# A change to a kernel

A Trainium2 kernel in Tile. Each change is traced through the code before it is run; then its result is given, and at the end why.

## The inputs

From the reference program:

~~~python
D_MODEL = 1024
BATCH = 1
SEQ = 512
DEPTH = 2
CHUNK = 64
N_A_LAYERS = DEPTH // 2
N_B_LAYERS = DEPTH - N_A_LAYERS
MLA_HEADS = 8
Q_LORA = 384
KV_LORA = 256
NOPE_DIM = 128
ROPE_DIM = 64
V_DIM = 128
ROPE_THETA = 10000.0
Q_BLOCK = 128
B_HEADS = 16
B_HEAD_DIM = 64
LEFT_CHUNKS = 8
BAND = (LEFT_CHUNKS + 1) * CHUNK
MAX_REL = 256
REL_TABLE = MAX_REL + CHUNK
D_FF = -(-8 * D_MODEL // (3 * 256)) * 256
EPS = 1e-6
DEPTH_2 = 1
N_HEADS = 8
HEAD_DIM = 64
N_KV_GROUPS = 2
HEADS_PER_GROUP = N_HEADS // N_KV_GROUPS
ATTN_WIDTH = N_HEADS * HEAD_DIM
KV_WIDTH = N_KV_GROUPS * HEAD_DIM
CMP_BLOCK = 32
CMP_STRIDE = 16
CMP_HIDDEN = 128
SEL_BLOCK = 64
SEL_TOP = 16
WINDOW = 512
Q_CHUNK = 64
FORCE_BONUS = 1.0e4
NEG_INF = -1.0e30
CONV_CH = 512
CONV_WIDTH = 31
FFN_DIM = 2816
FFN_CONV_WIDTH = 3
NORM_EPS = 1e-6
IN_SIZES = (ATTN_WIDTH, KV_WIDTH, KV_WIDTH, KV_WIDTH, KV_WIDTH, KV_WIDTH, KV_WIDTH,
            3 * N_HEADS, 2 * CONV_CH, 2 * D_MODEL)
N_IN = sum(IN_SIZES)
def setup_inputs(seed=0):
    out = dict(first_inputs(seed))
    for name, value in second_inputs(seed + 1).items():
        if name != "x":
            out[name + "_2"] = value
    return out
def setup_inputs(seed=0):
    import zlib
    import numpy as np
    out = dict(_drawn_inputs(seed))
    spreads = {}
    factors = {'norm1_g_2': 4.783,
     'cmp_pe_k_2': 8.0,
     'cmp_pe_v_2': 7.585,
     'cmp_k_w1_2': 5.377,
     'cmp_k_w2_2': 5.47,
     'conv_dw_b_2': 8.0,
     'conv_ln_g_2': 5.845,
     'conv_ln_b_2': 22.098,
     'norm2_g_2': 2.827,
     'ffn_dw_b_2': 7.447}
    for name, (base, spread) in spreads.items():
        noise = np.random.default_rng([zlib.crc32(name.encode()), seed]).standard_normal(out[name].shape)
        drawn = base * np.exp(spread * noise) if base else spread * noise
        out[name] = __import__('jax').numpy.asarray(drawn.astype(out[name].dtype))
    for name, factor in factors.items():
        out[name] = (out[name] * factor).astype(out[name].dtype)
    return out
~~~

## The kernel

This version passes the check below.

~~~python
import math
from contextlib import ExitStack
import concourse.bass as bass
import concourse.tile as tile
from concourse import mybir
from concourse.masks import make_identity
F32 = mybir.dt.float32
F32R = mybir.dt.float32r
I32 = mybir.dt.int32
AF = mybir.ActivationFunctionType
ALU = mybir.AluOpType
AX = mybir.AxisListType
PSUM = bass.MemoryType.PSUM
P = 128
S = 512
D = 1024
NT = S // P
NK = D // P
FF = 2816
NF = FF // P
EPS = 1e-6
NEG = -1.0e30
MLA_H, Q_LORA, KV_LORA, NOPE, ROPE, VD = 8, 384, 256, 128, 64, 128
B_H, HD = 16, 64
N_H, G, J = 8, 2, 4
NCMP = 32
CONV_CH, CONV_W = 512, 31
PAD = CONV_W - 1
class Net:
    def __init__(self, ctx, tc, A, out):
        self.tc, self.nc, self.A, self.out = tc, tc.nc, A, out
        pool = lambda name, **k: ctx.enter_context(tc.tile_pool(name=name, **k))
        self.const = pool("const", bufs=1)
        self.wp = pool("wp", bufs=1)
        self.xp = pool("xp", bufs=1)
        self.scrp = pool("scrp", bufs=1)
        self.smallp = pool("smallp", bufs=8)
        self.psp = pool("psp", bufs=1, space=PSUM)
        self.n = 0
        nc = self.nc
        self.ident = self.const.tile([P, P], F32, name="ident")
        make_identity(nc, self.ident)
        self.nhalf = self.const.tile([P, 1], F32, name="nhalf")
        nc.gpsimd.memset(self.nhalf, -0.5)
        self.X = [self.xp.tile([P, D], F32, name=f"X{t}") for t in range(NT)]
        self.xH = self.xL = None
    def nm(self, s):
        self.n += 1
        return f"{s}_{self.n}"
    def ps(self, tag):
        bufs = {"a": 3, "s": 2, "t": 2, "o": 1}[tag]
        return self.psp.tile([P, 512], F32, tag=tag, bufs=bufs, name=self.nm("ps" + tag))
    def scr(self, cols=512, dtype=F32):
        return self.scrp.tile([P, 512], dtype, tag="scr", bufs=6, name=self.nm("scr"))[:, :cols]
    def small(self, cols=1):
        return self.smallp.tile([P, 4], F32, tag="sm", bufs=24, name=self.nm("sm"))[:, :cols]
    def gain(self, src, cols=D):
        t = self.scrp.tile([P, D], F32, tag="gain", bufs=2, name=self.nm("gain"))
        self.nc.sync.dma_start(t[:, :cols], src.to_broadcast([P, cols]))
        return t
    def split(self, H, L, src, scale=None):
        if scale is not None:
            self.nc.scalar.activation(H, src, AF.Copy, scale=scale)
            self.nc.vector.scalar_tensor_tensor(L, src, scale, H.bitcast(F32), op0=ALU.mult, op1=ALU.subtract)
            return
        self.nc.scalar.copy(H, src)
        self.nc.vector.tensor_sub(L, src, H.bitcast(F32))
    def wload(self, src, shape, gains=None):
        nc = self.nc
        a, b = shape
        n = a * b
        raw = self.wp.tile([P, 1024], F32, tag="raw", bufs=2, name=self.nm("raw"))
        H = self.wp.tile([P, 1024], F32R, tag="wH", bufs=5, name=self.nm("wH"))
        L = self.wp.tile([P, 1024], F32R, tag="wL", bufs=5, name=self.nm("wL"))
        view = lambda t: t[:, :n].rearrange("p (a b) -> p a b", a=a)
        raw3, H3, L3 = view(raw), view(H), view(L)
        nc.sync.dma_start(raw3, src)
        if gains is None:
            self.split(H[:, :n], L[:, :n], raw[:, :n])
        else:
            for i in range(a):
                g = gains[:, i:i + 1]
                nc.scalar.activation(H3[:, i], raw3[:, i], AF.Copy, scale=g)
                nc.vector.scalar_tensor_tensor(
                    L3[:, i], raw3[:, i], g, H3[:, i].bitcast(F32), op0=ALU.mult, op1=ALU.subtract)
        return H3, L3
    def mm3(self, ps, sH, sL, mH, mL, first, last):
        nc = self.nc
        nc.tensor.matmul(ps, sH, mH, start=first, stop=False)
        nc.tensor.matmul(ps, sH, mL, start=False, stop=False)
        nc.tensor.matmul(ps, sL, mH, start=False, stop=last)
    def projT(self, items, nk, xH, xL, segs=((0, S),)):
        for lo, hi in segs:
            for ps, wH, wL in items:
                for k in range(nk):
                    self.mm3(ps[:, lo:hi], wH(k), wL(k), xH(k)[:, lo:hi], xL(k)[:, lo:hi], k == 0, k == nk - 1)
    def rstd(self, ms, more=0.0):
        r = self.small()
        self.nc.gpsimd.tensor_scalar(r, ms, more, EPS, op0=ALU.add, op1=ALU.add)
        self.nc.gpsimd.tensor_tensor(r, r, self.nhalf, op=ALU.pow)
        return r
    def new_xT(self):
        self.xH = self.xp.tile([P, NK, S], F32R, tag="xH", name=self.nm("xH"))
        self.xL = self.xp.tile([P, NK, S], F32R, tag="xL", name=self.nm("xL"))
    def xh(self, k):
        return self.xH[:, k]
    def xl(self, k):
        return self.xL[:, k]
    def prenorm(self, t, g):
        nc = self.nc
        tok = slice(t * P, (t + 1) * P)
        ms = self.small(2)
        for h in range(2):
            nc.scalar.activation(self.scr(), self.X[t][:, h * 512:(h + 1) * 512], AF.Square,
                                 scale=1.0 / 32, accum_out=ms[:, h:h + 1])
        r = self.rstd(ms[:, 0:1], ms[:, 1:2])
        for h in range(2):
            xn = self.scr()
            xs = self.X[t][:, h * 512:(h + 1) * 512]
            if g is None:
                nc.vector.tensor_scalar(xn, xs, r, None, op0=ALU.mult)
            else:
                nc.vector.scalar_tensor_tensor(xn, xs, r, g[:, h * 512:(h + 1) * 512], op0=ALU.mult, op1=ALU.mult)
            ps = self.ps("s")
            for k in range(4):
                nc.tensor.transpose(ps[:, k * P:(k + 1) * P], xn[:, k * P:(k + 1) * P], self.ident)
            ps4 = ps.rearrange("p (k c) -> p k c", k=4)
            self.split(self.xH[:, 4 * h:4 * h + 4, tok], self.xL[:, 4 * h:4 * h + 4, tok], ps4)
    def down(self, nk, sH, sL, src, on_half, on_done):
        nch = nk // 2
        tail = 3
        acc = [[self.ps(x) for x in ("s", "s", "t", "o")], None]
        def block(h, c, H, L, t):
            tok = slice(t * P, (t + 1) * P)
            for i in range(2):
                k = 2 * c + i
                ps = acc[h][t]
                self.nc.tensor.matmul(ps, sH(k)[:, tok], H[:, i], start=k == 0, stop=False)
                self.nc.tensor.matmul(ps, sH(k)[:, tok], L[:, i], start=False, stop=False)
                self.nc.tensor.matmul(ps, sL(k)[:, tok], H[:, i], start=False, stop=k == nk - 1)
        for c in range(nch):
            w = self.wload(src(0, c), (2, 512))
            for t in range(NT):
                block(0, c, *w, t)
        for t in range(NT):
            on_half(t, acc[0][t])
        acc[1] = [self.ps(x) for x in ("a", "a", "a", "t")]
        for c in range(nch - tail):
            w = self.wload(src(1, c), (2, 512))
            for t in range(NT):
                block(1, c, *w, t)
        ws = [self.wload(src(1, c), (2, 512)) for c in range(nch - tail, nch)]
        for t in range(NT):
            for i, w in enumerate(ws):
                block(1, nch - tail + i, *w, t)
            on_done(t, acc[0][t], acc[1][t])
    def down_norm(self, nk, sH, sL, src, post_g, then):
        nc = self.nc
        ms = [self.small(2) for t in range(NT)]
        post_g = self.gain(post_g)
        then = then()
        def sq(t, ps, i):
            nc.scalar.activation(self.scr(), ps, AF.Square, scale=1.0 / 32, accum_out=ms[t][:, i:i + 1])
        def done(t, p0, p1):
            sq(t, p1, 1)
            r = self.rstd(ms[t][:, 0:1], ms[t][:, 1:2])
            for h, ps in enumerate((p0, p1)):
                c = slice(h * 512, (h + 1) * 512)
                y = self.scr()
                nc.vector.scalar_tensor_tensor(y, ps, r, post_g[:, c], op0=ALU.mult, op1=ALU.mult)
                nc.gpsimd.tensor_tensor(self.X[t][:, c], self.X[t][:, c], y, op=ALU.add)
            then(t)
        self.down(nk, sH, sL, src, lambda t, ps: sq(t, ps, 0), done)
    def down_add(self, nk, sH, sL, src, then):
        nc = self.nc
        then = then()
        def half(t, ps, h=0):
            c = slice(h * 512, (h + 1) * 512)
            nc.vector.tensor_add(self.X[t][:, c], self.X[t][:, c], ps)
        def done(t, p0, p1):
            half(t, p1, 1)
            then(t)
        self.down(nk, sH, sL, src, half, done)
    def ffn(self, wa, wb, wd, fin, conv=None):
        nc = self.nc
        with self.tc.tile_pool(name=self.nm("ffn"), bufs=1) as fp:
            fH = fp.tile([P, NF, S], F32R, name=self.nm("fH"))
            fL = fp.tile([P, NF, S], F32R, name=self.nm("fL"))
            def finish(f, pa, pb):
                if conv is None:
                    s = self.scr()
                    nc.scalar.activation(s, pa, AF.Silu)
                    o = self.scr()
                    nc.vector.tensor_mul(o, s, pb)
                else:
                    us = []
                    for ps, c in ((pa, f), (pb, NF + f)):
                        u = self.scr()
                        nc.scalar.activation(u, ps, AF.Identity, scale=conv[:, c, 2:3], bias=conv[:, c, 3:4])
                        for d in (1, 2):
                            nc.vector.scalar_tensor_tensor(
                                u[:, d:], ps[:, :S - d], conv[:, c, 2 - d:3 - d], u[:, d:], op0=ALU.mult, op1=ALU.add)
                        us.append(u)
                    nc.scalar.activation(us[0], us[0], AF.Silu)
                    o = us[0]
                    nc.vector.tensor_mul(o, us[0], us[1])
                self.split(fH[:, f], fL[:, f], o)
            f = 0
            while f < NF:
                n = 2 if f == 0 else 1
                items, segs = [], ((0, 256), (256, 512)) if f == 0 else ((0, S),)
                for g in range(f, f + n):
                    for w in (wa, wb):
                        H, L = self.wload(w(g), (NK, P))
                        items.append((self.ps("t" if len(items) == 3 else "a"),
                                      lambda k, H=H: H[:, k], lambda k, L=L: L[:, k]))
                self.projT(items, NK, self.xh, self.xl, segs)
                for g in range(n):
                    finish(f + g, items[2 * g][0], items[2 * g + 1][0])
                f += n
            fin(NF, lambda k: fH[:, k], lambda k: fL[:, k], wd)
    def softmax_pv(self, ap, scores, bias, gate, pv, first, last):
        nc = self.nc
        mn, sm, rc = self.small(NT), self.small(NT), self.small(NT)
        s = []
        for i in range(NT):
            n = (i + 1) * P
            c = slice(i, i + 1)
            ps = self.ps("s")[:, :n]
            scores(i, ps)
            si = ap.tile([P, n], F32, tag=f"s{i}", bufs=2, name=self.nm("s"))
            nc.vector.tensor_tensor_reduce(si, ps, bias[:, S - n:], op0=ALU.add, op1=ALU.min, scale=1.0,
                                           scalar=-NEG, accum_out=mn[:, c])
            nc.scalar.activation(si, si, AF.Exp, scale=-1.0, bias=mn[:, c], accum_out=sm[:, c])
            nc.vector.reciprocal(rc[:, c], sm[:, c])
            if gate is None:
                nc.vector.tensor_scalar(si, si, rc[:, c], None, op0=ALU.mult)
            elif i == NT - 1:
                nc.vector.tensor_mul(rc[:, c], rc[:, c], gate(i))
                nc.scalar.activation(si, si, AF.Copy, scale=rc[:, c])
            else:
                nc.vector.tensor_scalar(si, si, rc[:, c], gate(i), op0=ALU.mult, op1=ALU.mult)
            s.append(si)
        for j in range(NT):
            n = S - j * P
            pt = self.ps("t")[:, :n]
            for i in range(j, NT):
                nc.tensor.transpose(pt[:, (i - j) * P:(i - j + 1) * P], s[i][:, j * P:(j + 1) * P], self.ident)
            pH = ap.tile([P, n], F32R, tag=f"pH{j}", name=self.nm("pH"))
            pL = ap.tile([P, n], F32R, tag=f"pL{j}", name=self.nm("pL"))
            self.split(pH, pL, pt)
            pv(j, pH, pL, j * P, first and j == 0, last and j == NT - 1)
    def stack_q(self, ap, ps, half, scale=1.0, bufs=4):
        nc = self.nc
        q = ap.tile([P, S], F32R, tag="qs", bufs=bufs, name=self.nm("qs"))
        r = slice(64 * half, 64 * half + 64)
        o = slice(64 - 64 * half, 128 - 64 * half)
        nc.scalar.activation(q[r], ps[r], AF.Copy, scale=scale)
        nc.vector.scalar_tensor_tensor(q[o], ps[r], scale, q[r].bitcast(F32), op0=ALU.mult, op1=ALU.subtract)
        return q
    def stack_k(self, ap, ps, half, bufs, dma=True):
        nc = self.nc
        kA = ap.tile([P, S], F32R, tag="kA", bufs=bufs, name=self.nm("kA"))
        kB = ap.tile([P, S], F32R, tag="kB", bufs=bufs, name=self.nm("kB"))
        r = slice(64 * half, 64 * half + 64)
        o = slice(64 - 64 * half, 128 - 64 * half)
        nc.scalar.copy(kA[r], ps[r])
        nc.vector.tensor_sub(kB[r], ps[r], kA[r].bitcast(F32))
        if dma:
            nc.gpsimd.dma_start(kA[o], kA[r])
            nc.gpsimd.dma_start(kB[o], kB[r])
        else:
            nc.scalar.copy(kA[o], ps[r])
            nc.vector.tensor_sub(kB[o], ps[r], kA[r].bitcast(F32))
        return kA, kB
    def scores64(self, q, kA, kB):
        nc = self.nc
        def f(i, ps):
            n = (i + 1) * P
            qi = q[:, i * P:(i + 1) * P]
            nc.tensor.matmul(ps, qi, kA[:, :n], start=True, stop=False)
            nc.tensor.matmul(ps, qi, kB[:, :n], start=False, stop=True)
        return f
    def pv64(self, po, v):
        nc = self.nc
        def f(j, pH, pL, lo, first, last):
            nc.tensor.matmul(po[:, lo:], v(j), pH, start=first, stop=False)
            nc.tensor.matmul(po[:, lo:], v(j), pL, start=False, stop=last)
        return f
    def merge64(self, po, o, half):
        nc = self.nc
        r = slice(64 * half, 64 * half + 64)
        x = slice(64 - 64 * half, 128 - 64 * half)
        nc.scalar.copy(o[r], po[x])
        return nc.vector.tensor_add(o[r], o[r], po[r])
    def rope_tables(self, ap):
        nc, A = self.nc, self.A
        n = NT * 32
        pos_i = ap.tile([P, NT], I32, name="pos_i")
        nc.sync.dma_start(pos_i, A["positions"])
        pos = ap.tile([P, NT], F32, name="pos")
        nc.vector.tensor_copy(pos, pos_i)
        inv = ap.tile([P, 32], F32, name="inv")
        nc.sync.dma_start(inv, A["inv_freq"].to_broadcast([P, 32]))
        ang = self.scr(n)
        for t in range(NT):
            nc.vector.tensor_scalar(ang[:, t * 32:(t + 1) * 32], inv, pos[:, t:t + 1], None, op0=ALU.mult)
        MAGIC = 12582912.0
        INV2PI = 1.0 / (2.0 * math.pi)
        C = (6.28125, 0.0019340515136718750, 2.0 * math.pi - 6.28125 - 0.0019340515136718750)
        res = []
        for name, quarter in (("cos", 0.25), ("sin", 0.0)):
            k = self.scr(n)
            r = ap.tile([P, n], F32, name="r" + name)
            nc.vector.tensor_scalar(k, ang, INV2PI, quarter, op0=ALU.mult, op1=ALU.add)
            nc.vector.tensor_scalar(k, k, MAGIC, None, op0=ALU.add)
            nc.vector.tensor_scalar(k, k, MAGIC, None, op0=ALU.subtract)
            nc.vector.scalar_tensor_tensor(r, k, -C[0], ang, op0=ALU.mult, op1=ALU.add)
            for c in C[1:]:
                nc.vector.scalar_tensor_tensor(r, k, -c, r, op0=ALU.mult, op1=ALU.add)
            if quarter:
                nc.vector.tensor_scalar(r, r, math.pi / 2, None, op0=ALU.add)
            nc.vector.tensor_scalar(r, r, -3.1415925, 3.1415925, op0=ALU.max, op1=ALU.min)
            nc.scalar.activation(r, r, AF.Sin)
            res.append(r.rearrange("p (t f) -> p t f", t=NT))
        return res
    def rope(self, dst, src, cos, sin, h):
        nc = self.nc
        bc = lambda a: a.unsqueeze(1).to_broadcast([P, h, 32])
        t1, t2 = src[:, :, 0:32], src[:, :, 32:64]
        m = self.scr(2 * h * 32).rearrange("p (s h f) -> p s h f", s=2, h=h)
        nc.vector.tensor_mul(dst[:, :, 0:32], t1, bc(cos))
        nc.vector.tensor_mul(dst[:, :, 32:64], t2, bc(cos))
        nc.vector.tensor_mul(m[:, 0], t2, bc(sin))
        nc.vector.tensor_mul(m[:, 1], t1, bc(sin))
        nc.vector.tensor_sub(dst[:, :, 0:32], dst[:, :, 0:32], m[:, 0])
        nc.vector.tensor_add(dst[:, :, 32:64], dst[:, :, 32:64], m[:, 1])
    def mla(self, post_g, then):
        nc, A = self.nc, self.A
        scale = -(NOPE + ROPE) ** -0.5
        with self.tc.tile_pool(name="mla", bufs=1) as ap:
            cos, sin = self.rope_tables(ap)
            gqkv = self.gain(A["mla_g"], Q_LORA + KV_LORA)
            mask = self.scrp.tile([P, D], F32, tag="gain", bufs=2, name="cmask")[:, :S]
            nc.gpsimd.memset(mask, 0.0)
            nc.gpsimd.memset(mask[0:64, S - 64:], -NEG)
            NC = 6
            cH = ap.tile([P, NC, S], F32R, name="cH")
            cL = ap.tile([P, NC, S], F32R, name="cL")
            w1 = [self.wload(A["mla_wa1"][c], (2, 512)) for c in range(4)]
            pa = []
            for t in range(NT):
                tok = slice(t * P, (t + 1) * P)
                p = self.ps("aaao"[t])
                for k in range(NK):
                    H, L = w1[k // 2]
                    self.mm3(p, self.xh(k)[:, tok], self.xl(k)[:, tok], H[:, k % 2], L[:, k % 2], k == 0, k == NK - 1)
                pa.append(p)
            w2 = [self.wload(A["mla_wa2"][c], (4, 192)) for c in range(2)]
            for t in range(NT):
                tok = slice(t * P, (t + 1) * P)
                p1, p2 = pa[t], self.ps("s")
                for k in range(NK):
                    H, L = w2[k // 4]
                    self.mm3(p2[:, :192], self.xh(k)[:, tok], self.xl(k)[:, tok], H[:, k % 4], L[:, k % 4],
                             k == 0, k == NK - 1)
                ms = self.small(4)
                j = self.scr()
                nc.scalar.activation(j[:, :384], p1[:, :384], AF.Square, scale=Q_LORA ** -0.5, accum_out=ms[:, 0:1])
                nc.scalar.activation(j[:, 384:512], p1[:, 384:], AF.Square, scale=1 / 16, accum_out=ms[:, 1:2])
                nc.scalar.activation(j[:, 0:128], p2[:, :128], AF.Square, scale=1 / 16, accum_out=ms[:, 2:3])
                rq, rk = self.rstd(ms[:, 0:1]), self.rstd(ms[:, 1:2], ms[:, 2:3])
                n1, n2 = self.scr(), self.scr(256)
                nc.vector.scalar_tensor_tensor(n1[:, :384], p1[:, :384], rq, gqkv[:, :384], op0=ALU.mult, op1=ALU.mult)
                nc.vector.scalar_tensor_tensor(n1[:, 384:], p1[:, 384:], rk, gqkv[:, 384:512], op0=ALU.mult, op1=ALU.mult)
                nc.vector.scalar_tensor_tensor(n2[:, :128], p2[:, :128], rk, gqkv[:, 512:640], op0=ALU.mult, op1=ALU.mult)
                kr = n2[:, 128:].rearrange("p (h f) -> p h f", h=2)
                self.rope(kr[:, 0:1], p2[:, 128:192].unsqueeze(1), cos[:, t], sin[:, t], 1)
                nc.vector.tensor_copy(kr[:, 1:2], kr[:, 0:1])
                for n, src, lo in ((4, n1, 0), (2, n2, 4)):
                    ps = self.ps("t")
                    for b in range(n):
                        nc.tensor.transpose(ps[:, b * P:(b + 1) * P], src[:, b * P:(b + 1) * P], self.ident)
                    self.split(cH[:, lo:lo + n, tok], cL[:, lo:lo + n, tok],
                               ps[:, :n * P].rearrange("p (b c) -> p b c", b=n))
            kA, kB = cH[:, 5], cL[:, 5]
            qr = ap.tile([P, MLA_H, S], F32R, name="qr")
            wr = [self.wload(A["mla_wqr"][:, 0:2], (2, 512)), self.wload(A["mla_wqr"][:, 2:3], (1, 512))]
            for t in range(NT):
                tok = slice(t * P, (t + 1) * P)
                p = self.ps("a")
                for k in range(3):
                    H, L = wr[k // 2]
                    self.mm3(p, cH[:, k, tok], cL[:, k, tok], H[:, k % 2], L[:, k % 2], k == 0, k == 2)
                rot = self.scr()
                self.rope(rot.rearrange("p (h f) -> p h f", h=8), p.rearrange("p (h f) -> p h f", h=8),
                          cos[:, t], sin[:, t], 8)
                ps = self.ps("t")
                for b in range(4):
                    nc.tensor.transpose(ps[:, b * P:(b + 1) * P], rot[:, b * P:(b + 1) * P], self.ident)
                ps4 = ps.rearrange("p (b c) -> p b c", b=4)
                for half in range(2):
                    r = slice(64 * half, 64 * half + 64)
                    o = slice(64 - 64 * half, 128 - 64 * half)
                    nc.scalar.activation(qr[r, half::2, tok], ps4[r], AF.Copy, scale=scale)
                    nc.vector.scalar_tensor_tensor(qr[o, half::2, tok], ps4[r], scale,
                                                   qr[r, half::2, tok].bitcast(F32), op0=ALU.mult, op1=ALU.subtract)
            self.new_xT()
            oH, oL = self.xH, self.xL
            for hp in range(MLA_H // 2):
                wq = self.wload(A["mla_wqn"][hp], (3, 256))
                wkv = self.wload(A["mla_wkv"][hp], (2, 512))
                qn, kn = [], []
                for e in range(2):
                    for w, nk, base, off, lst, tag in ((wq, 3, 0, e * 128, qn, "qn"), (wkv, 2, 3, e * 256, kn, "kn")):
                        p = self.ps("a")
                        self.projT([(p, lambda k: w[0][:, k, off:off + P], lambda k: w[1][:, k, off:off + P])], nk,
                                   lambda k: cH[:, base + k], lambda k: cL[:, base + k])
                        H = ap.tile([P, S], F32R, tag=tag + "H", bufs=2, name=self.nm(tag))
                        L = ap.tile([P, S], F32R, tag=tag + "L", bufs=2, name=self.nm(tag))
                        self.split(H, L, p, scale if lst is qn else None)
                        lst.append((H, L))
                v = [[ap.tile([P, NT, P], F32R, tag=tag, bufs=3, name=self.nm(tag)) for tag in ("vH", "vL")]
                     for e in range(2)]
                wv = [x.rearrange("p k (h c) -> p k h c", h=2)[:, :, :, 128:] for x in wkv]
                for t2 in range(2):
                    p = self.ps("a")
                    for t in (2 * t2, 2 * t2 + 1):
                        tok = slice(t * P, (t + 1) * P)
                        pp = p[:, (t % 2) * 256:(t % 2) * 256 + 256].rearrange("p (h c) -> p h c", h=2)
                        for k in range(2):
                            self.mm3(pp, cH[:, 3 + k, tok], cL[:, 3 + k, tok], wv[0][:, k], wv[1][:, k], k == 0, k == 1)
                    for e in range(2):
                        self.split(v[e][0][:, 2 * t2:2 * t2 + 2], v[e][1][:, 2 * t2:2 * t2 + 2],
                                   p.rearrange("p (t c) -> p t c", t=2)[:, :, e * 128:(e + 1) * 128])
                for e in range(2):
                    h = 2 * hp + e
                    vH, vL = v[e]
                    (qH, qL), (kH, kL) = qn[e], kn[e]
                    def scores(i, ps):
                        n, q = (i + 1) * P, slice(i * P, (i + 1) * P)
                        nc.tensor.matmul(ps, qr[:, h, q], kA[:, :n], start=True, stop=False)
                        nc.tensor.matmul(ps, qr[:, h, q], kB[:, :n], start=False, stop=False)
                        self.mm3(ps, qH[:, q], qL[:, q], kH[:, :n], kL[:, :n], False, True)
                    po = self.ps("o")
                    def pv(j, pH, pL, lo, first, last):
                        self.mm3(po[:, lo:], vH[:, j], vL[:, j], pH, pL, first, last)
                    self.softmax_pv(ap, scores, mask, None, pv, True, True)
                    self.split(oH[:, h], oL[:, h], po)
            self.new_xT()
            self.down_norm(MLA_H, lambda k: oH[:, k], lambda k: oL[:, k], lambda h, c: A["mla_wo"][h, c], post_g, then)
    def chunked(self, post_g, then):
        nc, A = self.nc, self.A
        with self.tc.tile_pool(name="chk", bufs=1) as ap:
            gk = ap.tile([P, NK], F32, name="gk")
            gq = ap.tile([P, NK], F32, name="gq")
            nc.sync.dma_start(gk, A["kv_src_g"])
            nc.sync.dma_start(gq, A["pre1_g"])
            oH = ap.tile([P, NK, S], F32R, name="o1H")
            oL = ap.tile([P, NK, S], F32R, name="o1L")
            for hq in range(B_H // 4):
                def load2(src, g):
                    w = [self.wload(src[hq, c], (4, 256), g[:, 4 * c:4 * c + 4]) for c in range(2)]
                    return (lambda k: w[k // 4][0][:, k % 4]), (lambda k: w[k // 4][1][:, k % 4])
                segs = ((0, 256), (256, 512)) if hq == 0 else ((0, S),)
                qk = []
                for src, g in ((A["wq1"], gq), (A["wk1"], gk)):
                    H, L = load2(src, g)
                    items = [(self.ps("a"), lambda k, e=e: H(k)[:, e * P:(e + 1) * P],
                              lambda k, e=e: L(k)[:, e * P:(e + 1) * P]) for e in range(2)]
                    self.projT(items, NK, self.xh, self.xl, segs)
                    if g is gq:
                        qk.append([self.stack_q(ap, items[e // 2][0], e % 2, -0.125) for e in range(4)])
                    else:
                        qk.append([self.stack_k(ap, items[e // 2][0], e % 2, 4) for e in range(4)])
                H, L = load2(A["wv1"], gk)
                v = ap.tile([P, NT, 4, P], F32R, tag="v", bufs=1, name=self.nm("v"))
                for t in range(NT):
                    tok = slice(t * P, (t + 1) * P)
                    p = self.ps("a")[:, :256]
                    for k in range(NK):
                        self.mm3(p, self.xh(k)[:, tok], self.xl(k)[:, tok], H(k), L(k), k == 0, k == NK - 1)
                    self.split(v[:, t, :, 0:64], v[:, t, :, 64:128], p.rearrange("p (h c) -> p h c", h=4))
                for e in range(4):
                    h = 4 * hq + e
                    bias = ap.tile([P, S], F32, tag="bias", bufs=2, name=self.nm("bias"))
                    nc.sync.dma_start(bias, A["rel"][h])
                    nc.scalar.activation(bias, bias, AF.Copy, scale=-1.0)
                    nc.gpsimd.memset(bias[0:64, S - 64:], -NEG)
                    po = self.ps("o")
                    self.softmax_pv(ap, self.scores64(qk[0][e], *qk[1][e]), bias, None,
                                    self.pv64(po, lambda j, e=e: v[:, j, e]), True, True)
                    if e % 2 == 0:
                        o = self.scr()
                    self.merge64(po, o, e % 2)
                    if e % 2:
                        self.split(oH[:, h // 2], oL[:, h // 2], o)
            self.new_xT()
            self.down_norm(NK, lambda k: oH[:, k], lambda k: oL[:, k], lambda h, c: A["wo1"][h, c], post_g, then)
    def compress(self, cp, st, w1s):
        nc = self.nc
        w1 = cp.tile([P, 16, P], F32, tag="w1", bufs=1, name=self.nm("w1"))
        nc.sync.dma_start(w1, w1s)
        ph = self.ps("s")
        for l in range(16):
            nc.tensor.matmul(ph[:, :96].rearrange("p (g n) -> p g n", g=G + 1), w1[:, l],
                             st[:, :, 2 * l:2 * l + 16 * 31 + 1:16], start=l == 0, stop=l == 15)
        b = self.small()
        nc.vector.tensor_copy(b, ph[:, 64:65])
        hid = cp.tile([P, 64], F32, tag="hid", bufs=2, name=self.nm("hid"))
        nc.scalar.activation(hid, ph[:, :64], AF.Gelu_apprx_tanh, bias=b)
        return hid
    def nsa_block(self, then):
        nc, A = self.nc, self.A
        with ExitStack() as es:
            op = es.enter_context(self.tc.tile_pool(name="nsa_o", bufs=1))
            o2 = [op.tile([P, S], F32, name=f"o2_{c}") for c in range(4)]
            cw = op.tile([P, 4, CONV_W + 3], F32, name="cw")
            z2 = op.tile([P, 4, S], F32, name="z2")
            zs = [op.tile([P, PAD + S], F32, tag="z", bufs=4, name=f"z{c}") for c in range(4)]
            att = ExitStack()
            ap = att.enter_context(self.tc.tile_pool(name="nsa", bufs=1))
            def tproj(c, segs=((0, S),)):
                w = self.wload(A["win_t"][c], (NK, P))
                p = self.ps("a")
                self.projT([(p, lambda k: w[0][:, k], lambda k: w[1][:, k])], NK, self.xh, self.xl, segs)
                return p
            TQ, TKC, TVC, TKS, TU, TGM = 0, 4, 5, 6, 7, 15
            dist = ap.tile([P, S], F32, name="dist")
            nc.gpsimd.iota(dist, pattern=[[1, S]], base=-384, channel_multiplier=-1,
                           allow_small_or_imprecise_dtypes=True)
            nc.gpsimd.affine_select(dist, dist, pattern=[[-1, S]], compare_op=ALU.is_ge, fill=NEG,
                                    base=384, channel_multiplier=1)
            distc = ap.tile([P, NT, NCMP], F32, name="distc")
            nc.gpsimd.iota(distc, pattern=[[-P, NT], [16, NCMP]], base=31, channel_multiplier=-1,
                           allow_small_or_imprecise_dtypes=True)
            nc.gpsimd.affine_select(distc, distc, pattern=[[P, NT], [-16, NCMP]], compare_op=ALU.is_ge, fill=NEG,
                                    base=-31, channel_multiplier=1)
            valid = ap.tile([P, NT], F32, name="valid")
            nc.gpsimd.memset(valid, 1.0)
            nc.gpsimd.affine_select(valid, valid, pattern=[[P, NT]], compare_op=ALU.is_ge, fill=0.0,
                                    base=-31, channel_multiplier=1)
            quad = ap.tile([P, J], F32, name="quad")
            nc.gpsimd.memset(quad, 0.0)
            for j in range(J):
                nc.gpsimd.memset(quad[32 * j:32 * j + 32, j:j + 1], 1.0)
            def glu(c):
                pa, pg = tproj(TU + c), tproj(TU + 4 + c)
                sg = self.scr()
                nc.scalar.activation(sg, pg, AF.Sigmoid)
                nc.gpsimd.memset(zs[c][:, :PAD], 0.0)
                nc.vector.tensor_mul(zs[c][:, PAD:], sg, pa)
            def conv(c):
                nc.vector.tensor_scalar(z2[:, c], zs[c][:, 0:S], cw[:, c, 0:1], cw[:, c, CONV_W:CONV_W + 1],
                                        op0=ALU.mult, op1=ALU.add)
                for w in range(1, CONV_W):
                    nc.vector.scalar_tensor_tensor(z2[:, c], zs[c][:, w:w + S], cw[:, c, w:w + 1], z2[:, c],
                                                   op0=ALU.mult, op1=ALU.add)
            kcd = ap.tile([P, G * NCMP], F32, name="kcd")
            vcp = ap.tile([P, G, J, P], F32R, name="vcp")
            nc.sync.dma_start(cw, A["conv_w"])
            with self.tc.tile_pool(name="cmp", bufs=1) as cp:
                sts = []
                first = ((0, 256), (256, 512))
                ws = [self.wload(A["win_t"][c], (NK, P)) for c in (TKC, TVC)]
                ps2 = [self.ps("a"), self.ps("a")]
                self.projT([(ps2[i], lambda k, w=w: w[0][:, k], lambda k, w=w: w[1][:, k]) for i, w in enumerate(ws)],
                           NK, self.xh, self.xl, first)
                for i in range(2):
                    st = cp.tile([P, G + 1, 528], F32, name=self.nm("st"))
                    nc.gpsimd.memset(st[:, :G, 511:], 0.0)
                    nc.gpsimd.memset(st[:, G], 0.0)
                    nc.sync.dma_start(st[:, G, 0:32:2], A[("cmp_pe_k", "cmp_pe_v")[i]])
                    for g in range(G):
                        src = ps2[i][64 * g:64 * g + 64]
                        nc.vector.tensor_copy(st[0:64, g, 0:512], src)
                        nc.scalar.copy(st[64:128, g, 0:511], src[:, 1:])
                    sts.append(st)
                glu(0)
                w2k = cp.tile([P, P], F32, name="w2k")
                for e in range(2):
                    nc.sync.dma_start(w2k[:, 64 * e:64 * e + 64], A["cmp_k_w2"])
                w2v = cp.tile([P, 64], F32, name="w2v")
                nc.sync.dma_start(w2v, A["cmp_v_w2"])
                hk = self.compress(cp, sts[0], A["cmp_k_w1"])
                hv = self.compress(cp, sts[1], A["cmp_v_w1"])
                p = self.ps("s")
                nc.tensor.matmul(p[:, :64], w2k, hk, start=True, stop=True)
                nc.vector.tensor_copy(kcd, p[:, :64])
                for g in range(G):
                    h4 = self.scr(P)
                    nc.vector.tensor_copy(h4.rearrange("p (j n) -> p j n", j=J),
                                          hv[:, g * 32:(g + 1) * 32].unsqueeze(1).to_broadcast([P, J, NCMP]))
                    p = self.ps("s")
                    nc.tensor.matmul(p[:, :64], h4, w2v, start=True, stop=True)
                    vq = self.scr(J * 64).rearrange("p (j c) -> p j c", j=J)
                    nc.vector.tensor_tensor(vq, p[:, :64].unsqueeze(1).to_broadcast([P, J, 64]),
                                            quad.unsqueeze(2).to_broadcast([P, J, 64]), op=ALU.mult)
                    self.split(vcp[:, g, :, 0:64], vcp[:, g, :, 64:128], vq)
            gates = ap.tile([P, NT, 24], F32, name="gates")
            vS = ap.tile([P, NT, G, P], F32R, name="vS")
            vW = ap.tile([P, NT, G, P], F32R, name="vW")
            wn = [self.wload(A["win_n"][c], (2, 408)) for c in range(4)]
            pkw = self.ps("s")
            for t in range(NT):
                tok = slice(t * P, (t + 1) * P)
                p = self.ps("a")
                for k in range(NK):
                    H, L = wn[k // 2]
                    self.mm3(p[:, :408], self.xh(k)[:, tok], self.xl(k)[:, tok], H[:, k % 2], L[:, k % 2],
                             k == 0, k == NK - 1)
                kw = self.scr(P)
                nc.vector.tensor_copy(kw, p[:, 128:256])
                nc.tensor.transpose(pkw[:, tok], kw, self.ident)
                for dst, lo in ((vS, 0), (vW, 256)):
                    self.split(dst[:, t, :, 0:64], dst[:, t, :, 64:128],
                               p[:, lo:lo + 128].rearrange("p (g c) -> p g c", g=G))
                nc.scalar.activation(gates[:, t], p[:, 384:408], AF.Sigmoid)
            kw_t = ap.tile([P, S], F32, name="kw_t")
            nc.vector.tensor_copy(kw_t, pkw)
            ks_t = ap.tile([P, S], F32, name="ks_t")
            nc.scalar.copy(ks_t, tproj(TKS))
            conv(0)
            with self.tc.tile_pool(name="att2", bufs=1) as tp:
                for g in range(G):
                    kS, kW = self.stack_k(tp, ks_t, g, 2, False), self.stack_k(tp, kw_t, g, 2, False)
                    q = []
                    pc = self.ps("s")
                    for pr in range(2):
                        p = tproj(TQ + 2 * g + pr)
                        for e in range(2):
                            q.append(self.stack_q(tp, p, e, -0.125))
                    for j in range(J):
                        for i in range(NT):
                            c = (i * J + j) * NCMP
                            nc.tensor.matmul(pc[:, c:c + NCMP], q[j][:, i * P:(i + 1) * P].bitcast(F32),
                                             kcd[:, g * NCMP:(g + 1) * NCMP], start=True, stop=True)
                    sc = self.scr()
                    sc4 = sc.rearrange("p (i j n) -> p i j n", i=NT, j=J)
                    pc4 = pc.rearrange("p (i j n) -> p i j n", i=NT, j=J)
                    for j in range(J):
                        nc.vector.scalar_tensor_tensor(sc4[:, :, j], distc, 2.0 ** -(4 * g + j + 1), pc4[:, :, j],
                                                       op0=ALU.mult, op1=ALU.subtract)
                    s16 = sc.rearrange("p (r n) -> p r n", n=NCMP)
                    mx = tp.tile([P, 16], F32, tag="mxc", bufs=2, name=self.nm("mxc"))
                    sm = tp.tile([P, 16], F32, tag="smc", bufs=2, name=self.nm("smc"))
                    bc = lambda a: a.unsqueeze(2).to_broadcast([P, 16, NCMP])
                    nc.vector.tensor_reduce(mx, s16, axis=AX.X, op=ALU.max)
                    nc.vector.tensor_sub(s16, s16, bc(mx))
                    nc.scalar.activation(sc, sc, AF.Exp)
                    nc.vector.tensor_reduce(sm, s16, axis=AX.X, op=ALU.add)
                    nc.vector.reciprocal(sm, sm)
                    sm4 = sm.rearrange("p (i j) -> p i j", i=NT)
                    nc.vector.tensor_mul(sm4, sm4, gates[:, :, 12 * g:12 * g + 12:3])
                    nc.vector.tensor_mul(sm4, sm4, valid.unsqueeze(2).to_broadcast([P, NT, J]))
                    nc.vector.tensor_mul(s16, s16, bc(sm))
                    pt = self.ps("t")
                    for i in range(NT):
                        nc.tensor.transpose(pt[:, i * P:(i + 1) * P], sc[:, i * P:(i + 1) * P], self.ident)
                    pcH, pcL = self.scr(dtype=F32R), self.scr(dtype=F32R)
                    self.split(pcH, pcL, pt)
                    for j in range(J):
                        h = 4 * g + j
                        alibi = tp.tile([P, S], F32, tag="alibi", bufs=2, name=self.nm("alibi"))
                        nc.scalar.activation(alibi, dist, AF.Copy, scale=-2.0 ** -(h + 1))
                        po = self.ps("o")
                        for n in range(2):
                            nc.tensor.matmul(po, vcp[:, g, j], (pcH, pcL)[n], start=n == 0, stop=False)
                        for br, kk, v in ((1, kS, vS), (2, kW, vW)):
                            self.softmax_pv(tp, self.scores64(q[j], *kk), alibi,
                                            lambda i: gates[:, i, 3 * h + br:3 * h + br + 1],
                                            self.pv64(po, lambda jj: v[:, jj, g]), False, br == 2)
                        last = self.merge64(po, o2[h // 2], j % 2)
                        if (g, j) in ((0, 0), (0, 2), (1, 0)):
                            c = 1 + g * 2 + j // 2
                            glu(c)
            att.close()
            yp = es.enter_context(self.tc.tile_pool(name="yp", bufs=1))
            half = lambda n: yp.tile([P, 4, S], F32R, tag="half", bufs=2, name=self.nm(n))
            oH, oL = half("oH"), half("oL")
            for c in range(4):
                self.split(oH[:, c], oL[:, c], o2[c])
            t2 = lambda n, dtype=F32: yp.tile([P, S], dtype, tag="t2", bufs=20, name=self.nm(n))
            def gate(c, n):
                gt = t2(n)
                nc.scalar.activation(gt, tproj(TGM + c), AF.Sigmoid)
                return gt
            def branch(gt, f, b, sH, sL):
                w = self.wload(A["wbr"][b, f], (4, P))
                p = self.ps("a")
                self.projT([(p, lambda k: w[0][:, k], lambda k: w[1][:, k])], 4,
                           lambda k: sH[:, k], lambda k: sL[:, k])
                nc.vector.tensor_mul(gt, gt, p)
            ma, gb = [], []
            for f in range(NK):
                ma.append(gate(f, "ga"))
                branch(ma[f], f, 0, oH, oL)
            for f in range(NK):
                gb.append(gate(NK + f, "gb"))
            with self.tc.issue_after(last.ins):
                for c in (1, 2, 3):
                    conv(c)
            zn = [op.tile([P, PAD + S], F32, tag="z", bufs=4, name=f"zn{t}")[:, :S] for t in range(NT)]
            yH, yL = half("yH"), half("yL")
            for t in range(NT):
                ps = self.ps("s")
                for c in range(4):
                    nc.tensor.transpose(ps[:, c * P:(c + 1) * P], z2[:, c, t * P:(t + 1) * P], self.ident)
                st = self.smallp.tile([P, 8], F32, tag="bn", bufs=4, name=self.nm("bn"))
                nc.vector.bn_stats(st[:, 0:6], ps)
                nc.vector.bn_aggr(st[:, 6:8], st[:, 0:6])
                r = self.rstd(st[:, 7:8])
                nc.vector.tensor_scalar(zn[t], ps, st[:, 6:7], r, op0=ALU.subtract, op1=ALU.mult)
            for c in range(4):
                ps = self.ps("t")
                for t in range(NT):
                    nc.tensor.transpose(ps[:, t * P:(t + 1) * P], zn[t][:, c * P:(c + 1) * P], self.ident)
                y = self.scr()
                nc.scalar.activation(y, ps, AF.Silu, scale=cw[:, c, CONV_W + 1:CONV_W + 2],
                                     bias=cw[:, c, CONV_W + 2:CONV_W + 3])
                self.split(yH[:, c], yL[:, c], y)
            m = []
            for f in range(NK):
                branch(gb[f], f, 1, yH, yL)
                nc.vector.tensor_add(gb[f], gb[f], ma[f])
                m.append((t2("mH", F32R), t2("mL", F32R)))
                self.split(*m[f], gb[f])
            self.new_xT()
            self.down_add(NK, lambda k: m[k][0], lambda k: m[k][1], lambda h, c: A["wout"][h, c], then)
    def run(self, stop=99):
        nc, A = self.nc, self.A
        stages = []
        for t in range(NT):
            for h in range(2):
                nc.sync.dma_start(self.X[t][:, h * 512:(h + 1) * 512], A["x"][t * P:(t + 1) * P, h * 512:(h + 1) * 512])
        self.new_xT()
        g = self.gain(A["attn_pre_g"][0:1])
        for t in range(NT):
            self.prenorm(t, g)
        def done():
            for t in range(NT):
                nc.sync.dma_start(self.out[t * P:(t + 1) * P], self.X[t])
        def norm_with(src):
            def start():
                g = None if src is None else self.gain(src)
                return lambda t: self.prenorm(t, g)
            return start
        nothing = lambda: lambda t: None
        row = lambda k, l: A[k][l:l + 1]
        self.mla(row("attn_post_g", 0), norm_with(row("ffn_pre_g", 0)) if stop > 0 else nothing)
        if stop <= 0:
            return done()
        ff = lambda l: (lambda f: A["w_gate"][l, f], lambda f: A["w_up"][l, f], lambda h, c: A["w_down"][l, h, c])
        def back(post_g, then):
            def fin(*a):
                self.new_xT()
                self.down_norm(*a, post_g, then)
            return fin
        self.ffn(*ff(0), back(row("ffn_post_g", 0), norm_with(None)))
        if stop <= 1:
            return done()
        self.chunked(row("attn_post_g", 1), norm_with(row("ffn_pre_g", 1)))
        if stop <= 2:
            return done()
        self.ffn(*ff(1), back(row("ffn_post_g", 1), norm_with(A["norm1_g"])))
        if stop <= 3:
            return done()
        self.nsa_block(norm_with(A["norm2_g"]))
        if stop <= 4:
            return done()
        cw = self.smallp.tile([P, 2 * NF, 4], F32, tag="fcw", bufs=1, name="ffn_cw")
        nc.sync.dma_start(cw, A["ffn_conv"])
        def final():
            fg = self.gain(A["final_g"])
            return lambda t: last(t, fg)
        def last(t, fg):
            ms = self.small(2)
            for h in range(2):
                nc.scalar.activation(self.scr(), self.X[t][:, h * 512:(h + 1) * 512], AF.Square,
                                     scale=1.0 / 32, accum_out=ms[:, h:h + 1])
            r = self.rstd(ms[:, 0:1], ms[:, 1:2])
            for h in range(2):
                c = slice(h * 512, (h + 1) * 512)
                y = self.scr()
                nc.vector.scalar_tensor_tensor(y, self.X[t][:, c], r, fg[:, c], op0=ALU.mult, op1=ALU.mult)
                nc.sync.dma_start(self.out[t * P:(t + 1) * P, c], y)
        self.ffn(lambda f: A["w_up2"][f], lambda f: A["w_up2"][NF + f], lambda h, c: A["w_down2"][h, c],
                 lambda *a: self.down_add(*a, final), conv=cw)
def layout(i):
    import numpy as np
    c = lambda a: np.ascontiguousarray(np.asarray(a))
    i = {k: np.asarray(v) for k, v in i.items()}
    def cols(w, n):
        K, M = w.shape
        return c(w.reshape(K // P, P, M // n, n).transpose(2, 1, 0, 3))
    def rows(w, k, n):
        K, M = w.shape
        return c(w.reshape(K // (k * P), k, P, M // n, n).transpose(3, 0, 2, 1, 4))
    o = {"x": c(i["x"][0])}
    o["positions"] = c(i["positions"].reshape(NT, P).T)
    o["inv_freq"] = (np.float32(1.0) / (10000.0 ** (np.arange(0, 64, 2) / 64)).astype(np.float32)).reshape(1, 32)
    for k in ("attn_pre_g", "attn_post_g", "ffn_pre_g", "ffn_post_g"):
        o[k] = c(i[k])
    o["pre1_g"] = c(i["attn_pre_g"][1].reshape(NK, P).T)
    o["kv_src_g"] = c(i["kv_src_g"].reshape(NK, P).T)
    o["mla_g"] = c(np.concatenate([i["mla_g_q"], i["mla_g_kv"]], axis=1))
    wa = i["mla_w_a"][0]
    o["mla_wa1"] = rows(wa[:, :512], 2, 512)[0]
    o["mla_wa2"] = rows(wa[:, 512:], 4, 192)[0]
    uq = i["mla_w_uq"][0].reshape(Q_LORA, MLA_H, NOPE + ROPE)
    o["mla_wqn"] = cols(uq[:, :, :NOPE].reshape(Q_LORA, -1), 256)
    o["mla_wqr"] = cols(uq[:, :, NOPE:].reshape(Q_LORA, -1), 512)[0]
    o["mla_wkv"] = cols(i["mla_w_ukv"][0], 512)
    o["mla_wo"] = rows(i["mla_w_o"][0], 2, 512)
    o["w_gate"] = np.stack([cols(w, P) for w in i["ffn_w_gate"]])
    o["w_up"] = np.stack([cols(w, P) for w in i["ffn_w_up"]])
    o["w_down"] = np.stack([rows(w, 2, 512) for w in i["ffn_w_down"]])
    o["wq1"] = c(rows(i["b_w_q"][0], 4, 256))
    o["wk1"] = c(rows(i["w_kv_shared"][:, :D], 4, 256))
    o["wv1"] = c(rows(i["w_kv_shared"][:, D:], 4, 256))
    o["wo1"] = rows(i["b_w_o"][0], 2, 512)
    rel = np.arange(P)[:, None] - np.arange(S)[None, :] + 384
    o["rel"] = c(i["b_rel_table"][0][:, np.clip(rel, -63, 256) + 63])
    o["norm1_g"] = c(i["norm1_g_2"])
    o["norm2_g"] = c(i["norm2_g_2"])
    o["final_g"] = c(i["final_g_2"].reshape(1, D))
    w = i["w_in_2"][0]
    o["win_t"] = cols(np.concatenate([w[:, 0:512], w[:, 512:768], w[:, 768:896], w[:, 1304:]], axis=1), P)
    o["win_n"] = rows(w[:, 896:1304], 2, 408)[0]
    for k in ("k", "v"):
        o[f"cmp_pe_{k}"] = c(i[f"cmp_pe_{k}_2"][0].reshape(16, P).T)
        o[f"cmp_{k}_w1"] = cols(i[f"cmp_{k}_w1_2"][0], P)[0]
        o[f"cmp_{k}_w2"] = c(i[f"cmp_{k}_w2_2"][0])
    o["conv_w"] = c(np.concatenate([i["conv_dw_w_2"][0], i["conv_dw_b_2"], i["conv_ln_g_2"], i["conv_ln_b_2"]])
                    .T.reshape(4, P, CONV_W + 3).transpose(1, 0, 2))
    o["wbr"] = np.stack([cols(i["w_attn_br_2"][0], P), cols(i["w_conv_br_2"][0], P)])
    o["wout"] = rows(i["w_out_2"][0], 2, 512)
    o["w_up2"] = cols(i["ffn_w_up_2"][0], P)
    o["ffn_conv"] = c(np.concatenate([i["ffn_dw_w_2"][0], i["ffn_dw_b_2"]]).T.reshape(2 * NF, P, 4).transpose(1, 0, 2))
    o["w_down2"] = rows(i["ffn_w_down_2"][0], 2, 512)
    return o
def kernel(**inputs):
    import numpy as np
    import concourse.bacc as bacc
    from concourse.bass_utils import run_bass_kernel_spmd
    arrays = {f"in_{k}_dram": v for k, v in layout(inputs).items()}
    nc = bacc.Bacc("TRN2", target_bir_lowering=False, num_devices=1)
    A = {k[3:-5]: nc.dram_tensor(k, v.shape, mybir.dt.from_np(v.dtype), kind="ExternalInput").ap()
         for k, v in arrays.items()}
    out = nc.dram_tensor("out_0_dram", (S, D), F32, kind="ExternalOutput").ap()
    with tile.TileContext(nc) as tc, ExitStack() as ctx:
        Net(ctx, tc, A, out).run()
    r = run_bass_kernel_spmd(nc, [arrays], core_ids=[0])
    return np.asarray(r.results[0]["out_0_dram"]).reshape(1, S, D)
~~~

## The check

Each version is built for the chip and then run in the instruction-level simulator with its race detector on. The run must end, and the outputs must be finite and agree with the reference within bounds. A version can fail by a data race, a semaphore race, a deadlock, NaN or inf, wrong values, a read of memory that it has not written, or a refusal by the build. The simulator fills memory that was never written with NaN and refuses most reads of bytes that still belong to an earlier tile. Tile gives a tile its slot at its first write; tiles of one tag take their slots in the order in which the code first writes them, while other ready work may be reordered; a deadlock over slots is found when the kernel is built.

## Change 1, to the kernel above

~~~diff
--- before.py
+++ after.py
@@ -129,7 +129,7 @@
     def down(self, nk, sH, sL, src, on_half, on_done):
         nch = nk // 2
         tail = 3
-        acc = [[self.ps(x) for x in ("s", "s", "t", "o")], None]
+        acc = [[self.ps(x) for x in "ssto"], None]
         def block(h, c, H, L, t):
             tok = slice(t * P, (t + 1) * P)
             for i in range(2):
@@ -144,7 +144,7 @@
                 block(0, c, *w, t)
         for t in range(NT):
             on_half(t, acc[0][t])
-        acc[1] = [self.ps(x) for x in ("a", "a", "a", "t")]
+        acc[1] = [self.ps(x) for x in "aaao"]
         for c in range(nch - tail):
             w = self.wload(src(1, c), (2, 512))
             for t in range(NT):
@@ -442,7 +442,7 @@
                         nc.tensor.matmul(ps, qr[:, h, q], kA[:, :n], start=True, stop=False)
                         nc.tensor.matmul(ps, qr[:, h, q], kB[:, :n], start=False, stop=False)
                         self.mm3(ps, qH[:, q], qL[:, q], kH[:, :n], kL[:, :n], False, True)
-                    po = self.ps("o")
+                    po = self.ps("oa"[h % 2])
                     def pv(j, pH, pL, lo, first, last):
                         self.mm3(po[:, lo:], vH[:, j], vL[:, j], pH, pL, first, last)
                     self.softmax_pv(ap, scores, mask, None, pv, True, True)
@@ -487,7 +487,7 @@
                     nc.sync.dma_start(bias, A["rel"][h])
                     nc.scalar.activation(bias, bias, AF.Copy, scale=-1.0)
                     nc.gpsimd.memset(bias[0:64, S - 64:], -NEG)
-                    po = self.ps("o")
+                    po = self.ps("oa"[h % 2])
                     self.softmax_pv(ap, self.scores64(qk[0][e], *qk[1][e]), bias, None,
                                     self.pv64(po, lambda j, e=e: v[:, j, e]), True, True)
                     if e % 2 == 0:
@@ -663,7 +663,7 @@
                         h = 4 * g + j
                         alibi = tp.tile([P, S], F32, tag="alibi", bufs=2, name=self.nm("alibi"))
                         nc.scalar.activation(alibi, dist, AF.Copy, scale=-2.0 ** -(h + 1))
-                        po = self.ps("o")
+                        po = self.ps("oa"[h % 2])
                         for n in range(2):
                             nc.tensor.matmul(po, vcp[:, g, j], (pcH, pcL)[n], start=n == 0, stop=False)
                         for br, kk, v in ((1, kS, vS), (2, kW, vW)):
@@ -695,7 +695,7 @@
             for f in range(NK):
                 ma.append(gate(f, "ga"))
                 branch(ma[f], f, 0, oH, oL)
-            for f in range(NK):
+            for f in range(NK - 2):
                 gb.append(gate(NK + f, "gb"))
             with self.tc.issue_after(last.ins):
                 for c in (1, 2, 3):
@@ -719,6 +719,8 @@
                 nc.scalar.activation(y, ps, AF.Silu, scale=cw[:, c, CONV_W + 1:CONV_W + 2],
                                      bias=cw[:, c, CONV_W + 2:CONV_W + 3])
                 self.split(yH[:, c], yL[:, c], y)
+            for f in range(NK - 2, NK):
+                gb.append(gate(NK + f, "gb"))
             m = []
             for f in range(NK):
                 branch(gb[f], f, 1, yH, yL)
~~~

### Trace

1. The hunks, in order.
   - `down`, first: `acc[0]` takes its tags from the string "ssto" in place of the tuple.
   - `down`, second: `acc[1]` takes tags "aaao" in place of a, a, a, t. PSUM tags "t" and "o".
   - `mla`: `po` takes "o" for even `h` and "a" for odd `h`.
   - `chunked`: the same for its `po`.
   - `nsa_block`: the same for its `po`.
   - `nsa_block`: the loop over `gate(NK + f, "gb")` stops at `NK - 2`; gates 6 and 7 are made after the `yH`/`yL` loop. Tags "t2", "a", "raw", "wH", "wL".

2. First hunk. Iterating over "ssto" gives "s", "s", "t", "o", the same four strings as the tuple. `acc[0]` is therefore two "s" tiles, one "t", one "o", as before. Nothing changes here.

3. Second hunk, the counts. `ps` sets `bufs = {"a": 3, "s": 2, "t": 2, "o": 1}[tag]`. A tile is `[P, 512]` F32, which is 2 KiB per partition, one bank, so the eight slots fill the eight banks. Before, one `down` held s 2, a 3, t 2 (`acc[0][2]` and `acc[1][3]`), o 1: exactly eight. After, it asks for s 2, a 3, t 1, o 2. Tag "o" has one slot.

   Question: is `acc[0][3]` finished with before `acc[1][3]` is first written? That depends on the callbacks, so each caller is taken in turn.

4. `down_norm`, run with the numbers of the first call, from `mla`: `nk = MLA_H = 8`, so `nch = 4`, `tail = 3`.
   - c = 0 to 3 of half 0: `block(0, c, *w, t)` for t = 0 to 3. At c = 0, t = 3, k = 0 the matmul with `start=k == 0` makes the first write of `acc[0][3]`, which takes the single "o" slot once the last head's `po` is released. That head is h = 7, now tagged "a"; the last "o" `po` is h = 6, read by its `self.split(oH[:, h], oL[:, h], po)`. That release depends on nothing later.
   - `on_half(3, acc[0][3])` is `sq(t, ps, 0)`: a Square on ScalarE that reads `acc[0][3]` into `ms[3][:, 0:1]`. It copies no values out; the Square's main output is a throwaway `self.scr()`.
   - `range(nch - tail)` is `range(1)`: c = 0 of half 1, t = 0, 1, 2 write the three "a" tiles. At t = 3, k = 0, the matmul makes the first write of `acc[1][3]`, which now wants an "o" slot.
   - `done(3, p0, p1)` is the last user of `acc[0][3]`: `for h, ps in enumerate((p0, p1))` has `nc.vector.scalar_tensor_tensor(y, ps, r, ...)`, and with h = 0 the operand `ps` is `acc[0][3]`.

   So the "o" slot is released only after that vector read in `done(3, ...)`.

5. Can that read run before the first write of `acc[1][3]`? Its scalar `r` comes from `self.rstd(ms[t][:, 0:1], ms[t][:, 1:2])`, and `ms[3][:, 1:2]` is written by `sq(t, p1, 1)`, which reads `acc[1][3]`. The chain is:
   - first write of `acc[1][3]` needs the "o" slot;
   - the slot needs the read of `acc[0][3]` in `done(3)`;
   - that read needs `r`;
   - `r` needs `ms[3][:, 1:2]`;
   - that needs the finished `acc[1][3]`.

   The cycle closes on itself through data alone, so no reordering of ready work escapes it. The other accumulators cannot lend a bank: "t" has a free slot, yet slots belong to a tag. Sharing the bank is not an escape either, because both halves are live: the Trainium skill gives one bank per matmul output, and these are two full 512-column fp32 outputs.

6. Does the cycle reach a build that gets that far? `run` calls `self.mla(...)` as its first stage after the loads and prenorm, and `mla` ends with `self.down_norm(MLA_H, ...)`. It is on the unconditional path. The `ffn` calls with `back(...)` and `chunked` also use `down_norm`, with `nk = 22` and 8, and meet the same cycle at `c = 0` of half 1.

   The slot cycle is found when the kernel is built, so nothing is simulated.

7. `down_add`, for completeness. Here `on_half` is `half(t, ps)`, which adds `acc[0][t]` into `self.X[t]` on VectorE, and `done(t, p0, p1)` ignores `p0`. `acc[0][3]` is free after `half(3, ...)`, before `acc[1][3]` is wanted. The second hunk closes for the two callers of `down_add`; the fault is confined to `down_norm`.

8. `mla` hunk. With `h = 2 * hp + e`, `h % 2` equals `e`, so e = 0 takes "o" and e = 1 takes "a". During e = 1 the softmax uses "s" and "t" only, and `po` holds one of three "a" slots. The next pair's projections use one "a" tile at a time and each is released by its `split`. `po` of e = 1 is released by `self.split(oH[:, h], oL[:, h], po)`, which waits on nothing after it. No cycle.

9. `chunked` hunk. `h = 4 * hq + e`, so parity follows e again. The next `hq` asks for two "a" tiles in `items`, then two more; with one held by the last `po` until `merge64`, three slots suffice. `merge64` reads only `po[x]` and `po[r]`, the same partitions as before.

10. `nsa_block` `po` hunk. `h = 4 * g + j`, so odd j takes "a". The `glu(c)` calls, which take two "a" tiles, follow (0, 0), (0, 2) and (1, 0), all even j with `po` in "o". The next odd `po` is first written after `glu` asked for its tiles, and those are read by the Sigmoid and `tensor_mul`. The slots come free.

11. Deferred gates. `gb[6]` and `gb[7]` are appended before `branch(gb[f], f, 1, yH, yL)` uses index 6 or 7, so the list is whole. `gate` reads `self.xh`, `self.xl`; `self.new_xT()` comes only after the `m` loop, so the old tile still holds data. "t2" first writes stay ma 8, gb 8, then mH/mL in 20 slots, in the same order. The sigmoid reads one "a" bank and writes its `gt` tile. Nothing is read before it is written.

12. Weighing. The one fault is the second hunk: `acc[1][3]` and `acc[0][3]` share the single "o" slot inside `down_norm`, while each needs the other first. It is certain on every schedule, and sits in the first layer. The remaining hunks close. The forecast is a deadlock over PSUM slots, reported at build, at `mla`'s `down_norm`.

Verdict before the run: it deadlocks (chance of passing: 2 in 100).

### Result

The version deadlocked.

~~~text
DeadlockException: Deadlock detected!
Tile gain_735_3899 (needed by I-3900, InstDMACopy from kernel.py::59) is waiting for a slot of tag 'gain' of pool 'scrp' (bufs=2); all of that tag's slots are held by gain_420_1887, gain_421_1889.
Tile wH_514_2309 (needed by I-2312, InstTensorCopy from kernel.py::66) is waiting for a slot of tag 'wH' of pool 'wp' (bufs=5); all of that tag's slots are held by wH_447_2028, wH_450_2058, wH_453_2064, wH_456_2070, wH_510_2302.
Tile pso_445_2026 (needed by I-2051, InstMatmult from kernel.py::138) is waiting for a slot of tag 'o' of pool 'psp' (bufs=1); all of that tag's slots are held by pso_425_1894.
Tile raw_521_2322 (needed by I-2325, InstDMACopy from kernel.py::77) is waiting for a slot of tag 'raw' of pool 'wp' (bufs=2); all of that tag's slots are held by raw_513_2308, raw_517_2315.
Tile xH_414_1881 (needed by I-2119, InstTensorCopy from kernel.py::66) is waiting for a slot of tag 'xH' of pool 'xp' (bufs=1); all of that tag's slots are held by xH_124_743.
Tile pss_479_2169 (needed by I-2170, InstMatmult from kernel.py::126) is waiting for a slot of tag 's' of pool 'psp' (bufs=2); all of that tag's slots are held by pss_467_2114, pss_469_2123.
If the tiles on a line above must be live at the same time, raise bufs= for their tag or give some of them another tag.
  line 853, in kernel: with tile.TileContext(nc) as tc, ExitStack() as ctx:
~~~

## Trying a fix

Steps 4 and 5 found it: `pso_445_2026` is `acc[1][3]`, and the sole "o" slot's holder, `pso_425_1894`, is `acc[0][3]`. The repair must give `acc[1][3]` another tag's slot: "t" has two, one taken by `acc[0][2]`; "a" is full. Only this string sets both callers' tags.

~~~diff
--- before.py
+++ after.py
@@ -145,5 +145,5 @@
         for t in range(NT):
             on_half(t, acc[0][t])
-        acc[1] = [self.ps(x) for x in "aaao"]
+        acc[1] = [self.ps(x) for x in "aaat"]
         for c in range(nch - tail):
             w = self.wload(src(1, c), (2, 512))
~~~

One `down` now holds s 2, a 3, t 2, o 1, exactly the eight banks, so `acc[1][3]` no longer waits for `acc[0][3]`. The alternating `po` tiles stay: an odd head's "a" slot is released by its split or merge, before the second half needs three. The deferred gates keep the "t2" order. The remaining risk is an "a" slot cycle or a hazard that the build deadlock hid; neither appears in the code, so a pass is likely. Chance of passing: 93 in 100.

The patched version passed the check.

The pass confirms that moving `acc[1][3]` to "t" breaks the build cycle, on the simulator and not on a chip. The patch cures the fault and gives up one part of the change: this tile leaves "o". "Only this string sets both callers' tags" is false: "ssto" in `down` sets tags for both callers too. By the code, "sstt" there would also part the pair, though that was not run, so it was not `acc[1][3]` that had to move. Alternating `po` and the deferred gates passed together, not singly.

## Why change 1 failed

The rule comes from the message and from the code: a new tile waits until one of its own tag's slots comes free, so a tile whose last reader needs the new tile's contents may not hold the only slot of that tag. Before the change, `acc[1][3]` took "t", which has two slots, and `acc[0][3]` alone took "o", so the second half could finish while the first half stayed live.

On a chip. The build stops while the instructions are being ordered, so no program exists and nothing reaches a chip.

The trace in hindsight. Steps 4 and 5 decided it, and step 6 placed it in `mla`'s `down_norm`. Steps 2 and 8 to 11 cleared the other hunks. The first build stopped before these could be run; the patched version ran them together, alternating "oa" tags and deferred gates included, and passed.

To carry over. When an accumulator is moved to another PSUM tag, count the live tiles of each tag against its `bufs`, not the total of banks, and do so for every callback: one that reads the first half only after a statistic of the second half keeps both halves live.
